# A change to a kernel

A Trainium2 kernel in Tile. Each change is traced through the code before it is run; then its result is given, and at the end why.

## The inputs

From the reference program:

~~~python
D_MODEL = 1024
BATCH = 1
SEQ = 512
DEPTH = 1
HEAD_DIM = 64
N_HEADS_A = 8
N_HEADS_B = 8
N_HEADS = N_HEADS_A + N_HEADS_B
D_A = N_HEADS_A * HEAD_DIM
D_B = N_HEADS_B * HEAD_DIM
D_MIX = D_A + D_B
N_IDX_HEADS = 4
IDX_DIM = 64
TOPK_MAX = 256
DIL_PATTERNS = ((128, 1), (512, 4), (2048, 16))
BLOCK = 128
N_BUCKETS = 32
MAX_DISTANCE = 128
EPS = 1e-6
SPLITS = (D_A, D_A, D_A, D_A, N_IDX_HEADS * IDX_DIM, IDX_DIM, N_IDX_HEADS, D_B, D_B, D_B, D_B)
D_IN = sum(SPLITS)
SSD_EXPAND = 2
SSD_D_INNER = SSD_EXPAND * D_MODEL
SSD_HEAD_DIM = 64
SSD_HEADS = SSD_D_INNER // SSD_HEAD_DIM
SSD_GROUPS = 4
SSD_HEADS_PER_GROUP = SSD_HEADS // SSD_GROUPS
SSD_STATE = 128
SSD_CONV = 4
SSD_CHUNK = 128
SSD_CONV_CH = SSD_D_INNER + 2 * SSD_GROUPS * SSD_STATE
SSD_DT_MIN = 0.001
SSD_DT_MAX = 0.1
DA_HEAD_DIM = 64
DA_HEADS = D_MODEL // (2 * DA_HEAD_DIM)
DA_V_DIM = 2 * DA_HEAD_DIM
DA_WIDTH = DA_HEADS * 2 * DA_HEAD_DIM
Q_BLOCK = 128
N_BRANCH = 2
D_FF = 2816
def setup_inputs(seed=0):
    out = dict(first_inputs(seed))
    for name, value in second_inputs(seed + 1).items():
        if name != "x":
            out[name + "_2"] = value
    return out
def setup_inputs(seed=0):
    import zlib
    import numpy as np
    out = dict(_drawn_inputs(seed))
    spreads = {}
    factors = {'norm_gain': 4.105,
     'rel_bias': 4.439,
     'q_norm_a': 8.0,
     'k_norm_a': 8.0,
     'q_norm_b': 8.0,
     'k_norm_b': 8.0,
     'gate_b_2': 64.0,
     'ssd_conv_b_2': 32.168,
     'ssd_D_2': 23.624,
     'da_lambda_q1_2': 64.0,
     'da_lambda_k1_2': 25.416,
     'da_lambda_q2_2': 168.808,
     'ffn2_post_g_2': 27.281,
     'ffn1_pre_g_2': 8.0,
     'ffn1_post_g_2': 8.0,
     'mix_pre_g_2': 7.894,
     'ssd_dt_bias_2': 6.747,
     'ssd_A_log_2': 8.0,
     'ssd_norm_g_2': 8.0,
     'da_subln_g_2': 8.0,
     'mix_post_g_2': 8.0,
     'ffn2_pre_g_2': 5.05}
    for name, (base, spread) in spreads.items():
        noise = np.random.default_rng([zlib.crc32(name.encode()), seed]).standard_normal(out[name].shape)
        drawn = base * np.exp(spread * noise) if base else spread * noise
        out[name] = __import__('jax').numpy.asarray(drawn.astype(out[name].dtype))
    for name, factor in factors.items():
        out[name] = (out[name] * factor).astype(out[name].dtype)
    return out
~~~

## The kernel

This version passes the check below. Parts that the changes do not touch are left out, as marked.

~~~python
import math
from contextlib import ExitStack
import numpy as np
import concourse.bass as bass
import concourse.tile as tile
from concourse import mybir
from concourse.masks import make_identity
F32 = mybir.dt.float32
F32R = mybir.dt.float32r
I32 = mybir.dt.int32
AF = mybir.ActivationFunctionType
ALU = mybir.AluOpType
PSUM = bass.MemoryType.PSUM
DRAM = bass.MemoryType.DRAM
P = 128
S = 512
NT = S // P
D = 1024
KD = D // P
EPS = 1e-6
BIG = 1e30
N_BUCKETS = 32
TOPK = 128
DIL_PATTERNS = ((128, 1), (512, 4), (2048, 16))
NREV = 640
HALVES = (slice(0, S // 2), slice(S // 2, S))
DT_ORDER = (7, 3, 2, 5, 4, 0, 1, 6)
def f(ap):
    return ap.bitcast(F32)
def merge(*streams):
    live = [[0, n, g] for g, n in streams if g is not None]
    while live:
        x = min(live, key=lambda x: x[0] / max(x[1], 1))
        try:
            next(x[2])
            x[0] += 1
        except StopIteration:
            live.remove(x)
def seq(*streams):
    def run():
        for g, _ in streams:
            yield from g
    return run(), sum(n for _, n in streams)
def take(gen, n):
    def run():
        for _ in range(n):
            next(gen, None)
            yield
    return run(), n
class Net:
    def __init__(self, ctx, tc, a):
        self.tc, self.nc, self.a = tc, tc.nc, a
        pool = lambda name, bufs, **k: ctx.enter_context(tc.tile_pool(name=name, bufs=bufs, **k))
# ... lines 54 to 63 left out
        self.idn = self.con.tile([P, P], F32, name="idn")
        make_identity(nc, self.idn)
        self.ones = self.con.tile([P, P], F32, name="ones")
        nc.vector.memset(self.ones, 1.0)
    def defer(self, n, fn):
        self.later.append([n, fn])
    def tick(self):
        for x in self.later:
            x[0] -= 1
        while self.later and self.later[0][0] <= 0:
            self.later.pop(0)[1]()
    def flush(self):
        while self.later:
            self.later.pop(0)[1]()
    def nm(self, s):
        self.n += 1
        return f"{s}_{self.n}"
    def U(self, name, dt=F32):
        return self.up.tile([P, S], dt, name=self.nm(name), tag="u")
    def st(self, name, n, dt=F32):
        assert n <= 32
        t = self.small.tile([P, 32], dt, name=self.nm(name), tag="st", bufs=40)
        return t[:, :n]
    BANKS = {"mm": 3, "s": 2, "t": 2, "o": 1}
    def bank(self, tag):
        return self.ps.tile([P, S], F32, name=self.nm("ps_" + tag), tag=tag, bufs=self.BANKS[tag])
    def dense_banks(self, n):
        out = []
        for _ in range(n):
            out.append(self.bank(self.dense[self.nd % len(self.dense)]))
            self.nd += 1
        return out
    def rsqrt(self, v, n, name):
        nc = self.nc
        y, t = self.st(name + "y", n), self.st(name + "t", n)
        yi = y.bitcast(I32)
        nc.vector.tensor_scalar(yi, v.bitcast(I32), 1, None, op0=ALU.logical_shift_right)
        nc.vector.tensor_scalar(yi, yi, -1, 0x5F3759DF, op0=ALU.mult, op1=ALU.add)
        for _ in range(3):
            nc.vector.scalar_tensor_tensor(t, y, -0.5, y, op0=ALU.mult, op1=ALU.mult)
            nc.vector.tensor_tensor(t, t, v, op=ALU.mult)
            nc.vector.scalar_tensor_tensor(y, t, 1.5, y, op0=ALU.add, op1=ALU.mult)
        return y
    def bcast_cols(self, col, b):
        for c in range(col.shape[1]):
            self.nc.tensor.matmul(b[:, c * P:(c + 1) * P], col[:, c:c + 1].to_broadcast([P, P]), self.idn,
                                  start=True, stop=True)
    def rstd_feat(self, sq, name):
        nc = self.nc
        n = sq.shape[1] // P
        p = self.bank("t")
        for c in range(n):
            nc.tensor.matmul(p[:, c:c + 1], sq[:, c * P:(c + 1) * P], self.ones[:, 0:1], start=True, stop=True)
        v = self.st(name + "v", n)
        nc.vector.tensor_scalar(v, p[:, :n], 1.0 / D, EPS, op0=ALU.mult, op1=ALU.add)
        return self.rsqrt(v, n, name)
    def split(self, src, name, scale=None, out=None):
        nc = self.nc
        hi, lo = out or (self.U(name + "h", F32R), self.U(name + "l", F32R))
        if scale is None:
            nc.scalar.copy(hi, src)
            nc.vector.tensor_tensor(lo, src, f(hi), op=ALU.subtract)
        else:
            nc.scalar.activation(hi, src, AF.Copy, scale=scale)
            nc.vector.scalar_tensor_tensor(lo, src, scale, f(hi), op0=ALU.mult, op1=ALU.subtract)
        return hi, lo
    def wload(self, W, k0, nk, c0, w):
        nc = self.nc
        view = lambda t: t.rearrange("p (k m) -> p k m", m=P if w <= P else 256)[:, :nk, :w]
        raw = view(self.wp.tile([P, 1024], F32, name=self.nm("wr"), tag="wr", bufs=5))
        hi = view(self.wp.tile([P, 1024], F32R, name=self.nm("wh"), tag="wh", bufs=4))
        lo = view(self.wp.tile([P, 1024], F32R, name=self.nm("wl"), tag="wl", bufs=4))
        src = W[k0 * P:(k0 + nk) * P, c0:c0 + w]
        nc.sync.dma_start(raw, src.rearrange("(k p) m -> p k m", p=P))
        nc.scalar.copy(hi, raw)
        nc.vector.tensor_tensor(lo, raw, f(hi), op=ALU.subtract)
        return [(hi[:, k], lo[:, k]) for k in range(nk)]
    def mm3(self, p, ah, al, bh, bl, first, last):
        nc = self.nc
        nc.tensor.matmul(p, ah, bh, start=first, stop=False)
        nc.tensor.matmul(p, ah, bl, start=False, stop=False)
        nc.tensor.matmul(p, al, bh, start=False, stop=last)
    def feat_group(self, jobs, xs, k0=0, order=None, halves=False):
        nk = len(xs)
        step = 8 if max(job[2] for job in jobs) <= P else 4
        cols = [(i, j, min(P, w - j)) for i, (_, _, w, _, _) in enumerate(jobs) for j in range(0, w, P)]
        order = order or tuple(range(nk))
        pieces = {}
        def sweep(cs):
            n = cs.stop - cs.start
            banks = self.dense_banks(len(cols))
            for x, kk in enumerate(order):
                c = kk // step
                if c not in pieces:
                    kc = c * step
                    pieces[c] = [self.wload(W, k0 + kc, min(step, nk - kc), c0, w) for W, c0, w, _, _ in jobs]
                for (i, j, m), b in zip(cols, banks):
                    wh, wl = pieces[c][i][kk % step]
                    self.mm3(b[:m, :n], wh[:, j:j + m], wl[:, j:j + m], *(z[:, cs] for z in xs[kk]),
                             kk == order[0], kk == order[-1])
                if x % 2:
                    self.tick()
                    yield
            for (i, j, m), b in zip(cols, banks):
                jobs[i][3](jobs[i][4] + j // P, b[:m, :n], cs)
            self.tick()
            yield
        if halves:
            return [(sweep(cs), nk // 2 + 1) for cs in HALVES]
        return sweep(slice(0, S)), nk // 2 + 1
    def feat(self, W, xs, c0, ncols, evac, k0=0, wide=1, order=None, first=0):
        groups = [self.feat_group([(W, c0 + cg + c, min(256, ncols - cg - c), evac, first + (cg + c) // P)
                                   for c in range(0, min(256 * wide, ncols - cg), 256)], xs, k0, order)
                  for cg in range(0, ncols, 256 * wide)]
        return seq(*groups)
    def tok(self, W, xs, c0, ncols, evac):
        nk = len(xs)
        def run():
            for cg in range(0, ncols, 256):
                ws = self.wload(W, 0, 4, c0 + cg, 256) + self.wload(W, 4, 4, c0 + cg, 256)
                for t in range(NT):
                    b = self.dense_banks(1)[0][:, :256]
                    for k in range(nk):
                        xh, xl = (z[:, t * P:(t + 1) * P] for z in xs[k])
                        self.mm3(b, xh, xl, *ws[k], k == 0, k == nk - 1)
                    evac(cg // 256, t, b)
                    self.tick()
                    yield
        return run(), ncols // 256 * NT
    def load_vectors(self):
# ... lines 194 to 196 left out
        for name in ("norm_gain", "ffn1_pre_g_2", "ffn1_post_g_2", "mix_pre_g_2", "gate_b_2", "ssd_conv_b_2",
                     "ssd_norm_g_2", "da_subln_g_2", "mix_post_g_2", "ffn2_pre_g_2", "ffn2_post_g_2"):
            k = a[name].shape[1] // P
            rows.append((a[name][0].rearrange("(k p) -> k p", p=P), n, k))
            self.cols[name] = (0, n, k)
            n += k
        conv = [(a["ssd_conv_w_2"][0, j].rearrange("(k p) -> k p", p=P), 24 * j, 24) for j in range(4)]
        self.vecs = []
        for i, rs in enumerate((rows, conv)):
            m = rs[-1][1] + rs[-1][2]
            raw = self.con.tile([P, P], F32, name=f"vraw{i}")
# ... lines 208 to 211 left out
            v = self.con.tile([P, m], F32, name=f"vec{i}")
            nc.vector.tensor_copy(v, t)
            self.vecs.append(v)
    def gvec(self, name):
        i, o, k = self.cols[name]
        return self.vecs[i][:, o:o + k]
    def silu_feat(self, psum, rb, name):
        nc = self.nc
        z, th = self.U(name + "z"), self.U(name + "t")
        nc.vector.scalar_tensor_tensor(z, psum, 0.5, rb, op0=ALU.mult, op1=ALU.mult)
        nc.scalar.activation(th, z, AF.Tanh)
        nc.vector.scalar_tensor_tensor(z, th, 1.0, z, op0=ALU.add, op1=ALU.mult)
        return z
    def probs(self, q, k, qb, toe, L, nmax, den):
        nc = self.nc
        nk = (qb + 1) * P
        s = self.bank("s")[:, :nk]
        nc.tensor.matmul(s, q[:, qb * P:(qb + 1) * P], k[:, :nk], start=True, stop=True)
        nc.vector.tensor_tensor_reduce(out=L, in0=s, in1=toe, scale=-1.0, scalar=3.0e38, op0=ALU.add, op1=ALU.min,
                                       accum_out=nmax)
        nc.scalar.activation(L, L, AF.Exp, bias=nmax, scale=-1.0, accum_out=den)
    def softmax_part(self, s, bias, L, nmax, den):
        nc = self.nc
        nc.vector.tensor_tensor_reduce(out=L, in0=s, in1=bias, scale=-1.0, scalar=3.0e38, op0=ALU.add, op1=ALU.min,
                                       accum_out=nmax)
        nc.scalar.activation(L, L, AF.Exp, bias=nmax, scale=-1.0, accum_out=den)
    def to_pt(self, L, qb, alt):
        nc = self.nc
        pt = self.U("pt")
        b = self.bank("t")
        for kb in range(qb + 1):
            nc.tensor.transpose(b[:, kb * P:(kb + 1) * P], L[:, kb * P:(kb + 1) * P], self.idn)
        nk = (qb + 1) * P
        (nc.scalar.copy if alt else nc.vector.tensor_copy)(pt[:, :nk], b[:, :nk])
        return pt
    def qk_norm_proj(self, xs, rcol, c0, name, gain=None):
# ... lines 248 to 250 left out
        def evac(cg, t, b):
# ... lines 252 to 258 left out
            sq = self.U(name + "sq")[:, :256]
            nc.gpsimd.tensor_tensor(sq, raw, raw, op=ALU.mult)
            nc.vector.tensor_reduce(raws["ssq"][:, t * 4:(t + 1) * 4], sq.rearrange("p (h d) -> p h d", d=64),
                                    axis=mybir.AxisListType.X, op=ALU.add)
# ... lines 263 to 267 left out
            for tt in range(NT):
                w = raws[tt].rearrange("p (h d) -> p h d", d=64)
                nc.gpsimd.tensor_tensor(w, w, r[:, tt * 4:(tt + 1) * 4].unsqueeze(2).to_broadcast([P, 4, 64]),
                                        op=ALU.mult)
            for j in range(2):
# ... lines 273 to 275 left out
                if gain is None:
                    nc.vector.tensor_copy(out[cg * 2 + j], tb)
                else:
                    nc.scalar.activation(out[cg * 2 + j], tb, AF.Copy, scale=gain)
        return out, self.tok(self.a["w_in"][0], xs, c0, 512, evac)
    def v_proj(self, W, xs, rcol, c0, ncols, name):
        nc = self.nc
        out = [[self.U(name) for _ in range(ncols // S)] for _ in range(NT)]
        def evac(cg, t, b):
            o = out[t][cg // 2][:, (cg % 2) * 256:(cg % 2 + 1) * 256]
            nc.scalar.activation(o, b, AF.Copy, scale=rcol[:, t:t + 1])
        return out, self.tok(W, xs, c0, ncols, evac)
    def load_x(self):
        nc, a = self.nc, self.a
        self.res = [self.U(f"res{i}") for i in range(KD)]
        ssq = self.st("xssq", 2 * NT)
        for c in range(NT):
            xt = [self.U(f"xt{h}") for h in range(2)]
            for h in range(2):
                (nc.sync if h else nc.scalar).dma_start(xt[h], a["x"][0, c * P:(c + 1) * P, h * S:(h + 1) * S])
            for g in range(2):
                p = self.bank("mm")
                for j in range(4):
                    nc.tensor.transpose(p[:, j * P:(j + 1) * P], xt[g][:, j * P:(j + 1) * P], self.idn)
                for j in range(4):
                    o, i = self.res[g * 4 + j][:, c * P:(c + 1) * P], p[:, j * P:(j + 1) * P]
                    (nc.vector.tensor_copy if j % 2 else nc.scalar.copy)(o, i)
                sq = self.U("xsq")
                nc.scalar.activation(sq, xt[g], AF.Square, accum_out=ssq[:, 2 * c + g:2 * c + g + 1])
# ... lines 305 to 309 left out
    def toeplitz(self):
        nc, a = self.nc, self.a
        rb = self.con.tile([N_BUCKETS, 16], F32, name="relb")
        nc.sync.dma_start(rb, a["rel_bias"])
        tv = self.dram.tile([16, NREV], F32, name="tv")
# ... lines 315 to 324 left out
        for g in (2, 3, 0, 1):
            t = self.dram.tile([4, P, NREV], F32, name=f"tvs{g}")
            src = bass.AP(tensor=tv.tensor, offset=tv.offset + g * 4 * NREV, ap=[[NREV, 4], [0, P], [1, NREV]])
            nc.sync.dma_start(t, src)
            self.tvs.append((g, t))
        self.tvs = dict(self.tvs)
    def toe(self, h, nk):
        t = self.up.tile([P, S], F32, name=self.nm("toe"), tag="toe", bufs=3)[:, :nk]
        tv = self.tvs[h // 4]
        src = bass.AP(tensor=tv.tensor, offset=tv.offset + (h % 4) * P * NREV + P - 1 + S - nk,
                      ap=[[NREV - 1, P], [1, nk]])
        self.nc.sync.dma_start(t, src)
        return t
    def index_scores(self, qi, ki, wt, scores):
        nc = self.nc
        def run():
            for qb in range(1, NT):
                nk = (qb + 1) * P
                sc = self.U(f"score{qb}")[:, :nk]
                for h in range(4):
# ... lines 345 to 349 left out
                    if h == 0:
                        nc.vector.tensor_scalar(sc, s, 0.0, w, op0=ALU.max, op1=ALU.mult)
                    else:
                        r = self.U("relu")[:, :nk]
                        nc.scalar.activation(r, s, AF.Relu)
                        nc.vector.scalar_tensor_tensor(sc, r, w, sc, op0=ALU.mult, op1=ALU.add)
                    yield
                nc.gpsimd.affine_select(out=sc[:, nk - P:], in_=sc[:, nk - P:], pattern=[[-1, P]], base=0,
                                        channel_multiplier=1, compare_op=ALU.is_ge, fill=-3.0e38)
                scores.append(sc)
        return run(), 12
    def topk(self, scores, masks):
        nc = self.nc
        def run():
            for qb in range(1, NT):
# ... lines 365 to 367 left out
                for it in range(TOPK // 8):
                    m8 = self.small.tile([P, 8], F32, name=self.nm("m8"), tag="m8", bufs=2)
# ... lines 370 to 375 left out
                nc.vector.tensor_scalar(mk, mk, 1.0, BIG, op0=ALU.subtract, op1=ALU.mult)
                masks.append(mk)
        return run(), 3 * TOPK // 8
    def attend(self, qT, kT, v, h0, masks, name, out):
# ... lines 380 to 382 left out
        def scores(u):
            qb, h = units[u]
            nk = (qb + 1) * P
            if h == 0:
                den[qb] = self.st(name + "den", 8), self.st(name + "nmx", 8)
            bm = self.toe(h0 + h, nk)
            if masks[qb] is not None:
                nc.gpsimd.tensor_tensor(bm, masks[qb], bm, op=ALU.add)
            L[u] = self.U(name + "p")[:, :nk]
            off = 64 * (h % 2)
            self.probs(qT[h // 2][off:off + 64], kT[h // 2][off:off + 64], qb, bm, L[u],
                       den[qb][1][:, h:h + 1], den[qb][0][:, h:h + 1])
        def transposes(u):
            pts[u] = self.to_pt(L.pop(u), units[u][0], u % 2)
        def values(u):
# ... lines 398 to 404 left out
            if h == 7:
                rden = self.st(name + "rd", 8)
                nc.vector.reciprocal(rden, den[qb][0])
                ot = self.U(name + "ot")
                nc.vector.tensor_tensor(ot.rearrange("p (h d) -> p h d", d=64), o[qb].rearrange("p (h d) -> p h d", d=64),
                                        rden.unsqueeze(2).to_broadcast([P, 8, 64]), op=ALU.mult)
                tb = self.bank("t")
                for j in range(4):
                    nc.tensor.transpose(tb[:, j * P:(j + 1) * P], ot[:, j * P:(j + 1) * P], self.idn)
                r = self.U(name + "oT")
                nc.scalar.copy(r, tb)
                out.append(r)
        def run():
            n = len(units)
            for i in range(n + 3):
                if i < n:
                    scores(i)
                if 0 <= i - 2 < n:
                    transposes(i - 2)
                if 0 <= i - 3 < n:
                    values(i - 3)
                yield
        return run(), len(units) + 3
    def gate_mix(self, oT, sz, name):
        out = []
        for j in range(4):
            m = self.U(name)
            for qb in range(NT):
                qs = slice(qb * P, (qb + 1) * P)
                self.nc.vector.tensor_tensor(m[:, qs], oT[qb][:, j * P:(j + 1) * P], sz[j][:, qs], op=ALU.mult)
            out.append(self.split(m, name))
        return out
    def keep_res(self):
        self.kept = self.dram.tile([D, S], F32, name=self.nm("kept"))
        for i in range(KD):
            self.nc.sync.dma_start(self.kept[i * P:(i + 1) * P], self.res[i])
        self.res = None
    def load_res(self):
        self.res = [self.U("res") for i in range(KD)]
        for i in range(KD):
            self.nc.sync.dma_start(self.res[i], self.kept[i * P:(i + 1) * P])
    def block1(self, after):
        nc, a = self.nc, self.a
        W = a["w_in"][0]
        rcol = self.load_x()
        self.load_vectors()
        ng = self.gvec("norm_gain")
        xs = [self.split(self.res[i], f"x{i}", ng[:, i:i + 1]) for i in range(KD)]
        self.keep_res()
        gq = {}
        for s in "ab":
            g = self.con.tile([P, 2], F32, name="gqk" + s)
            for j, n in enumerate(("q_norm_", "k_norm_")):
                for h in range(2):
                    nc.sync.dma_start(g[h * 64:(h + 1) * 64, j:j + 1], a[n + s][0].unsqueeze(1))
            o = self.con.tile([P, 1], F32, name="gq" + s)
            nc.vector.tensor_scalar(o, g[:, 0:1], g[:, 1:2], 0.125, op0=ALU.mult, op1=ALU.mult)
            gq[s] = o
        rb = self.U("rb")
        tb = self.bank("t")
        self.bcast_cols(rcol, tb)
        nc.scalar.copy(rb, tb)
        qi = [self.U("qi") for _ in range(2)]
        ki, wi = self.U("ki"), self.U("wi")
        def evac_ki(m, b, cs):
            nc.vector.tensor_tensor(ki[0:64], b[0:64], rb[0:64], op=ALU.mult)
            nc.vector.tensor_copy(ki[64:128], ki[0:64])
            nc.scalar.copy(wi[64:68], b[64:68])
        self.dense = ["mm", "mm", "mm", "s"]
        merge(self.feat_group([(W, 2048, 256, lambda m, b, cs: nc.scalar.copy(qi[m], b), 0),
                               (W, 2304, 68, evac_ki, 0)], xs))
        self.dense = ["mm"]
        self.toeplitz()
        tb = self.bank("t")
        for c in range(NT):
            nc.tensor.transpose(tb[:, c * 4:(c + 1) * 4], wi[64:68, c * P:(c + 1) * P], self.idn[64:68, 64:68])
        wt = self.con.tile([P, 16], F32, name="wt")
        nc.vector.tensor_copy(wt, tb[:, :16])
        masks, scores = [None], [None]
        kT, dk = self.qk_norm_proj(xs, rcol, 2884, "kb")
        qT, dq = self.qk_norm_proj(xs, rcol, 2372, "qb", gq["b"])
        v, dv = self.v_proj(W, xs, rcol, 3396, 512, "vb")
        merge(seq(dk, dq, dv), self.index_scores(qi, ki, wt, scores))
        ob, zb, oa, za = [], [None] * 4, [], [None] * 4
        kA, dk = self.qk_norm_proj(xs, rcol, 512, "ka")
        qA, dq = self.qk_norm_proj(xs, rcol, 0, "qa", gq["a"])
        vA, dv = self.v_proj(W, xs, rcol, 1024, 512, "va")
        merge(self.attend(qT, kT, v, 8, [None] * NT, "b", ob), seq(dk, dq, dv), self.topk(scores, masks))
        def z_proj(c0, out, name):
            return self.feat(W, xs, c0, 512, lambda m, b, cs: out.__setitem__(m, self.silu_feat(b, rb, name)))
        def add_res(m, b, cs):
            nc.vector.tensor_tensor(self.res[m][:, cs], self.res[m][:, cs], b, op=ALU.add)
        def w_out(oT, z, name, k0):
            def run():
                if k0:
                    self.load_res()
                ms = self.gate_mix(oT, z, name)
                yield from self.feat(a["w_out"][0], ms, 0, D, add_res, k0=k0)[0]
            return run(), 12
        merge(self.attend(qA, kA, vA, 0, masks, "a", oa),
              seq(z_proj(3908, zb, "zb"), z_proj(1536, za, "za"), w_out(ob, zb, "mb", 4)))
        ms = self.gate_mix(oa, za, "ma")
        merge(self.feat(a["w_out"][0], ms, 0, D - 256, add_res))
        self.leave(a["w_out"][0], ms, D - 256, add_res, after)
    def begin(self, g, name):
        self.pre = (self.gvec(g), name, [], self.U(name + "acc"))
        self.xs = self.pre[2]
        self.rcol, self.rb = self.st(name + "rc", NT), self.U(name + "rb")
    def chain(self, half, post=None):
        nc = self.nc
        cs = HALVES[half]
        gc, name, xs, acc = self.pre or (None, "", None, None)
        def parts():
            if post:
                ys, yacc, yname = post
                r = self.rstd_feat(yacc[:, cs], yname)
                pb = self.bank("t")[:, :S // 2]
                self.bcast_cols(r, pb)
                yield
            for m in range(KD):
                if post:
                    nc.vector.tensor_tensor(ys[m][:, cs], ys[m][:, cs], pb, op=ALU.mult)
                    (nc.gpsimd if m else nc.vector).tensor_tensor(self.res[m][:, cs], self.res[m][:, cs],
                                                                  ys[m][:, cs], op=ALU.add)
                if self.pre:
                    if half == 0:
                        xs.append((self.U(name + "xh", F32R), self.U(name + "xl", F32R)))
                    self.split(self.res[m][:, cs], name, gc[:, m:m + 1], [z[:, cs] for z in xs[m]])
                if m % 2:
                    yield
            if not self.pre:
                self.store(half)
        def rstd():
            for m in range(KD):
                if m == 0:
                    nc.scalar.activation(acc[:, cs], self.res[0][:, cs], AF.Square)
                else:
                    t = self.U(name + "sq")[:, cs]
                    nc.scalar.activation(t, self.res[m][:, cs], AF.Square)
                    nc.gpsimd.tensor_tensor(acc[:, cs], acc[:, cs], t, op=ALU.add)
            yield
            r = self.rstd_feat(acc[:, cs], name)
            nc.vector.tensor_copy(self.rcol[:, 2 * half:2 * half + 2], r)
            b = self.bank("t")[:, :S // 2]
            self.bcast_cols(r, b)
            nc.scalar.copy(self.rb[:, cs], b)
            if half:
                self.keep_res()
            yield
        return (parts(), 5 if post else 4), (rstd(), 2)
    def enter(self, W, c0, evac):
        first, second = self.pending
        A, B = self.feat_group([(W, c0, 256, evac, 0)], self.xs, halves=True)
        merge(take(A[0], 4), seq(second[0], first[1]))
        merge(seq(A, take(B[0], 4)), second[1])
        merge(B)
    def leave(self, W, xs, c0, evac, after, post=None):
        A, B = self.feat_group([(W, c0, D - c0, evac, c0 // P)], xs, halves=True)
        merge(A)
        if after:
            self.begin(*after)
        else:
            self.pre = None
        chains = [self.chain(half, post) for half in range(2)]
        merge(B, chains[0][0])
        self.pending = chains
    def postnorm(self, W, hs, g, coef, name, tail, after):
        nc = self.nc
        gc = self.gvec(g)
        self.load_res()
        acc = self.U(name + "acc")
        ys = []
        def evac(m, b, cs):
            if m == len(ys):
                ys.append(self.U(name + "y"))
            nc.vector.tensor_scalar(ys[m][:, cs], b, gc[:, m:m + 1], coef, op0=ALU.mult, op1=ALU.mult)
            if m == 0:
                nc.scalar.activation(acc[:, cs], b, AF.Square)
            else:
                t = self.U(name + "sq")[:, cs]
                nc.scalar.activation(t, b, AF.Square)
                nc.vector.tensor_tensor(acc[:, cs], acc[:, cs], t, op=ALU.add)
        merge(self.feat(W, hs, 0, D - tail, evac))
        self.leave(W, hs, D - tail, evac, after, (ys, acc, name))
    def ffn(self, pre, after):
        nc, a = self.nc, self.a
        xs, rb = self.xs, self.rb
        Wg, Wu = a[pre + "_w_gate_2"][0], a[pre + "_w_up_2"][0]
        hs = []
        gate = {}
        self.dense = ["mm", "mm", "mm", "s", "s", "o"]
        def evac_gate(m, b, cs):
            if cs.start == 0:
                gate[m] = self.U(pre + "g")
            t = gate[m][:, cs]
            nc.vector.tensor_tensor(t, b, rb[:, cs], op=ALU.mult)
            nc.scalar.activation(t, t, AF.Silu)
        def evac_up(m, b, cs):
            u = self.U(pre + "u")
            nc.vector.tensor_tensor(u, b, rb, op=ALU.mult)
            nc.gpsimd.tensor_tensor(u, u, gate.pop(m), op=ALU.mult)
            hs.append(self.split(u, pre + "h"))
        self.enter(Wg, 0, evac_gate)
        groups = [self.feat_group([(Wu, 0, 256, evac_up, 0)], xs)]
        for c in range(256, Wg.shape[1], 256):
            groups.append(self.feat_group([(Wg, c, 256, evac_gate, c // P), (Wu, c, 256, evac_up, c // P)], xs))
        merge(seq(*groups))
        self.postnorm(a[pre + "_w_down_2"][0], hs, pre + "_post_g_2", 0.5, pre, P, after)
    def lam(self, lam_init):
        nc, a = self.nc, self.a
        t = self.con.tile([P, 4, 64], F32, name="lamv")
        for i, n in enumerate(("q1", "k1", "q2", "k2")):
            v = a[f"da_lambda_{n}_2"]
            nc.sync.dma_start(t[:, i], bass.AP(tensor=v.tensor, offset=v.offset, ap=[[0, P], [1, 64]]))
        e = self.con.tile([P, 2], F32, name="lame")
        for i in range(2):
            nc.vector.tensor_tensor_reduce(out=t[:, 2 * i], in0=t[:, 2 * i], in1=t[:, 2 * i + 1], scale=1.0, scalar=0.0,
                                           op0=ALU.mult, op1=ALU.add, accum_out=e[:, i:i + 1])
        nc.scalar.activation(e, e, AF.Exp)
        lam = self.con.tile([P, 1], F32, name="lam")
        nc.vector.tensor_tensor(lam, e[:, 0:1], e[:, 1:2], op=ALU.subtract)
        nc.vector.tensor_scalar(lam, lam, lam_init, None, op0=ALU.add)
        return lam
    def stack_q(self, x, name):
        nc = self.nc
        q0, q1 = self.U(name + "s", F32R), self.U(name + "s", F32R)
        nc.scalar.copy(q0[0:64], x[0:64])
        nc.scalar.copy(q1[64:128], x[64:128])
        nc.vector.tensor_tensor(q0[64:128], x[0:64], f(q0[0:64]), op=ALU.subtract)
        nc.vector.tensor_tensor(q1[0:64], x[64:128], f(q1[64:128]), op=ALU.subtract)
        return q0, q1
    def stack_k(self, x, name):
        nc = self.nc
        k0, k1, lo = (self.U(name + "s", F32R) for _ in range(3))
        nc.scalar.copy(k0[0:64], x[0:64])
        nc.scalar.copy(k1[64:128], x[64:128])
        nc.scalar.copy(k0[64:128], x[0:64])
        nc.scalar.copy(k1[0:64], x[64:128])
        nc.gpsimd.tensor_tensor(lo[0:64], x[0:64], f(k0[0:64]), op=ALU.subtract)
        nc.gpsimd.tensor_tensor(lo[64:128], x[64:128], f(k1[64:128]), op=ALU.subtract)
        return k0, k1, lo
    def qk(self, s, q, k, i, qs, nk):
        hs = slice(64 * i, 64 * i + 64)
        self.nc.tensor.matmul(s, q[i][:, qs], k[i][:, :nk], start=True, stop=False)
        self.nc.tensor.matmul(s, q[i][hs, qs], k[2][hs, :nk], start=False, stop=True)
    def diff_attention(self, q, k, v, lam, lam_init, da):
        nc = self.nc
        dist = self.U("dist")
        nc.gpsimd.iota(dist, pattern=[[-1, S]], base=S - P, channel_multiplier=1, allow_small_or_imprecise_dtypes=True)
        nc.gpsimd.affine_select(out=dist, in_=dist, pattern=[[-1, S]], base=S - P, channel_multiplier=1,
                                compare_op=ALU.is_ge, fill=1.0e33)
        sub = self.con.tile([P, 1], F32, name="subg")
        nc.vector.tensor_scalar(sub, self.gvec("da_subln_g_2"), 1.0 - lam_init, None, op0=ALU.mult)
        units = [(h, qb) for h in range(8) for qb in range(NT)]
        A, pts, o, oc, ssq, toes = {}, {}, {}, {}, {}, {}
        lags = {}
        def scores(u):
            h, qb = units[u]
            nk = (qb + 1) * P
            if qb == 0:
                toes[h] = self.U("toe")
                nc.gpsimd.tensor_scalar(toes[h], dist, -(2.0 ** -(h + 1)), None, op0=ALU.mult)
            L = [self.U("dp")[:, :nk] for _ in range(2)]
            nmax, den = self.st("dmx", 2), self.st("dden", 2)
            for i in range(2):
                s = self.bank("s")[:, :nk]
                self.qk(s, q[h], k[h], i, slice(qb * P, (qb + 1) * P), nk)
                self.softmax_part(s, toes[h][:, S - nk:], L[i], nmax[:, i:i + 1], den[:, i:i + 1])
            A[u] = L, den
        def weights(u):
            (L0, L1), den = A[u]
            nc.vector.reciprocal(den, den)
            nc.vector.tensor_tensor(den[:, 1:2], den[:, 1:2], lam, op=ALU.mult)
            nc.gpsimd.tensor_tensor(L1, L1, den[:, 1:2].to_broadcast(L1.shape), op=ALU.mult)
        def combine(u):
            (L0, L1), den = A[u]
            nc.vector.scalar_tensor_tensor(L0, L0, den[:, 0:1], L1, op0=ALU.mult, op1=ALU.subtract)
# ... lines 682 to 696 left out
        def squares(h):
            oc[h] = self.U("doc")
            nc.vector.tensor_scalar(oc[h], o.pop(h), -(2.0 ** 71), 2.0 ** 71, op0=ALU.max, op1=ALU.min)
            if h % 2 == 0:
                ssq[h] = self.st("dssq", 2 * NT)
            sq = self.U("dsq")
            for i in range(NT):
                n = h % 2 * NT + i
                nc.scalar.activation(sq[:, i * P:(i + 1) * P], oc[h][:, i * P:(i + 1) * P], AF.Square,
                                     scale=2.0 ** -40, accum_out=ssq[h - h % 2][:, n:n + 1])
        def norm(h):
            n = 2 * NT
            w, ok = self.st("dv", n), self.st("dok", n)
            s = ssq.pop(h)
            nc.vector.tensor_scalar(w, s, 1.0 / P, EPS * 2.0 ** -80, op0=ALU.mult, op1=ALU.add)
            nc.vector.tensor_scalar(ok, s, 2.0 ** 48, 2.0 ** -40, op0=ALU.is_lt, op1=ALU.mult)
            r = self.rsqrt(w, n, "d")
            nc.vector.tensor_tensor(r, r, ok, op=ALU.mult)
            for i in range(2):
                x = oc[h + i].rearrange("p (q e) -> p q e", e=P)
                nc.gpsimd.tensor_tensor(x, x, r[:, i * NT:(i + 1) * NT].unsqueeze(2).to_broadcast([P, NT, P]),
                                        op=ALU.mult)
        def finish(h):
            tb = self.bank("t")
            x = oc.pop(h)
            for qb in range(NT):
                nc.tensor.transpose(tb[:, qb * P:(qb + 1) * P], x[:, qb * P:(qb + 1) * P], self.idn)
            da.append(self.split(tb, "da", sub))
        n = len(units)
        def run():
# ... lines 727 to 741 left out
    def conv_silu(self, m, psum, rb, out):
        nc = self.nc
        x, y, th = self.U("cx"), self.U("cy"), self.U("cth")
        nc.vector.tensor_tensor(x, psum, rb, op=ALU.mult)
        tap = lambda j: self.cw[:, 24 * j + m:24 * j + m + 1]
        nc.scalar.activation(y, x, AF.Identity, scale=tap(3), bias=self.cb[:, m:m + 1])
        for j in range(1, 4):
            nc.vector.scalar_tensor_tensor(y[:, j:], x[:, :S - j], tap(3 - j), y[:, j:], op0=ALU.mult, op1=ALU.add)
        nc.scalar.activation(th, y, AF.Tanh)
        nc.vector.scalar_tensor_tensor(out, th, 1.0, y, op0=ALU.add, op1=ALU.mult)
    def row_bc(self, name, n):
        v = self.a[name]
        t = self.con.tile([P, n], F32, name=name + "_bc")
        self.nc.sync.dma_start(t, bass.AP(tensor=v.tensor, offset=v.offset, ap=[[0, P], [1, n]]))
        return t
    def ssd_decays(self, W, xs, rb):
        nc, a = self.nc, self.a
        con = lambda n: self.con.tile([P, P], F32, name=n)
        bias = self.con.tile([32, 1], F32, name="dtb")
        nc.sync.dma_start(bias, a["ssd_dt_bias_2"].rearrange("a h -> h a"))
        raw = self.U("dtraw")
        def evac(m, b, cs):
            nc.vector.tensor_tensor(raw[:32], b, rb[:32], op=ALU.mult)
            nc.vector.tensor_scalar(raw[:32], raw[:32], bias, None, op0=ALU.add)
        yield from self.feat(W, xs, 5120, 32, evac, order=DT_ORDER)[0]
# ... lines 767 to 804 left out
        self.acd = self.dram.tile([P, P], F32, name="acd")
# ... lines 806 to 810 left out
        last, self.cmask = self.U("last")[:, :P], con("cmask")
        nc.gpsimd.memset(last, 1.0)
        nc.gpsimd.affine_select(out=last, in_=last, pattern=[[0, P]], base=-(P - 1), channel_multiplier=1,
                                compare_op=ALU.is_ge, fill=0.0)
        nc.gpsimd.memset(self.cmask, 0.0)
        nc.gpsimd.affine_select(out=self.cmask, in_=self.cmask, pattern=[[1, P]], base=0, channel_multiplier=-1,
                                compare_op=ALU.is_ge, fill=-BIG)
        b = self.bank("s")[:, :P]
# ... lines 819 to 824 left out
        nc.vector.tensor_tensor(self.ddt, self.ddt, self.dt, op=ALU.mult)
    def ssd_inputs(self, g, W, xs, rcolh, rb, pre):
        nc = self.nc
        pre["xt"] = [None] * 4
        def turned(x, put):
            def fn():
                tb = self.bank("t")
                for c in range(NT):
                    nc.tensor.transpose(tb[:, c * P:(c + 1) * P], x[:, c * P:(c + 1) * P], self.idn)
                t = self.U("xt")
                nc.scalar.copy(t, tb)
                put(t)
            self.defer(2, fn)
        def evac_x(m, b, cs):
            xT = self.U("xT")
            self.conv_silu(g * 4 + m, b, rb, xT)
            turned(xT, lambda t: pre["xt"].__setitem__(m, t))
        def evac_b(m, b, cs):
            pre["BT"] = self.U("BT")
            self.conv_silu(16 + g, b, rb, pre["BT"])
            turned(pre["BT"], lambda t: pre.__setitem__("Bt", t))
        def evac_c(m, b, cs):
            pre["CT"] = self.U("CT")
            self.conv_silu(20 + g, b, rb, pre["CT"])
        pre["sz"] = [None] * NT
        def evac_z(cg, t, b):
            if cg == 0:
                pre["sz"][t] = self.U("sz")
            o = pre["sz"][t][:, cg * 256:(cg + 1) * 256]
            th = self.U("zth")[:, :256]
            nc.scalar.activation(o, b, AF.Copy, scale=rcolh[:, t:t + 1])
            nc.scalar.activation(th, b, AF.Tanh, scale=rcolh[:, t:t + 1])
            nc.vector.scalar_tensor_tensor(o, th, 1.0, o, op0=ALU.add, op1=ALU.mult)
        return (self.feat_group([(W, 4096 + g * P, P, evac_b, 0), (W, 4608 + g * P, P, evac_c, 0)], xs),
                self.feat(W, xs, 2048 + g * S, S, evac_x), self.tok(W, xs, g * S, S, evac_z))
    def ssd_group(self, g, pre, out):
# ... lines 861 to 865 left out
        st = {"prev": None}
        ys, Ms, xts = [], {}, pre["xt"]
        ssq = self.st("yssq", NT)
        BT, CT, Bt, sz = pre["BT"], pre["CT"], pre["Bt"], pre["sz"]
        def decays(c, i):
            E = self.U("E").rearrange("p (h l) -> p h l", l=P)
            src = bass.AP(tensor=self.acd.tensor, offset=self.acd.offset + (c * 32 + h0 + 4 * i) * P,
                          ap=[[0, P], [P, 4], [1, P]])
            nc.sync.dma_start(E, src)
            nc.gpsimd.tensor_tensor(E, E, self.cmask.unsqueeze(1).to_broadcast([P, 4, P]), op=ALU.add)
            for e in range(4):
                nc.scalar.activation(E[:, e], E[:, e], AF.Exp, bias=heads(self.nac, c, 1, 4 * i + e))
            for e in range(4):
                nc.vector.scalar_tensor_tensor(E[:, e], E[:, e], heads(self.dt, c, 1, 4 * i + e),
                                               st["cb"][:, c * P:(c + 1) * P], op0=ALU.mult, op1=ALU.mult)
            Ms[c, i] = E
        def chunk(c):
            cs = slice(c * P, (c + 1) * P)
            if c < NT - 1:
                Xd = self.U("Xd")
                for m in range(4):
                    nc.gpsimd.tensor_tensor(v3(Xd[:, m * P:(m + 1) * P]), v3(xts[m][:, cs]),
                                            bc(heads(self.ddt, c, 2, 2 * m), 2), op=ALU.mult)
            XD = self.U("XD")
            for m in range(4):
                nc.gpsimd.tensor_tensor(v3(XD[:, m * P:(m + 1) * P]), v3(xts[m][:, cs]),
                                        bc(self.dsk[:, h0 + 2 * m:h0 + 2 * m + 2], 2), op=ALU.mult)
            yd = self.bank("s")
# ... lines 894 to 896 left out
            y = self.U("y")
            ys.append(y)
            nc.vector.tensor_tensor(y, yd, XD, op=ALU.add)
            yield
            if c > 0:
# ... lines 902 to 904 left out
                nc.vector.tensor_tensor(v3(t), v3(yo), bc(heads(self.eac, c)), op=ALU.mult)
                nc.gpsimd.tensor_tensor(y, y, t, op=ALU.add)
                yield
            if c < NT - 1:
# ... lines 909 to 911 left out
                if st["prev"] is None:
                    nc.scalar.copy(new, so)
                else:
                    t = self.U("pd")
                    nc.gpsimd.tensor_tensor(v3(t), v3(st["prev"]), bc(heads(self.cdec, c)), op=ALU.mult)
                    nc.vector.tensor_tensor(new, so, t, op=ALU.add)
                st["prev"] = new
                yield
        def gated(c):
            nc.gpsimd.tensor_tensor(ys[c], ys[c], sz[c], op=ALU.mult)
            nc.scalar.activation(self.U("ysq"), ys[c], AF.Square, accum_out=ssq[:, c:c + 1])
        def run():
# ... lines 924 to 939 left out
        def tail():
# ... lines 941 to 947 left out
            yield
            ng = self.gvec("ssd_norm_g_2")
            for m in range(4):
                tb = self.bank("t")
                for c in range(NT):
                    nc.tensor.transpose(tb[:, c * P:(c + 1) * P], ys[c][:, m * P:(m + 1) * P], self.idn)
                out.append(self.split(tb, "yk", ng[:, g * 4 + m:g * 4 + m + 1]))
                yield
        return (run(), 12), (tail(), 6)
    def mixer(self, after):
        nc, a = self.nc, self.a
        W = a["w_in_2"][0]
        lam_init = 0.8 - 0.6 * math.exp(0.0)
        xs, rb, rcol = self.xs, self.rb, self.rcol
        q, k, v, da = {}, {}, [[None] * 2 for _ in range(NT)], []
        half_k = {}
        def evac_k(m, b, cs):
            if cs.start == 0:
                half_k[m] = self.U("kT")
            nc.vector.tensor_tensor(half_k[m][:, cs], b, rb[:, cs], op=ALU.mult)
            if cs.stop == S:
                x = half_k.pop(m)
                self.defer(1, lambda: k.__setitem__(m, self.stack_k(x, "k")))
        def evac_q(m, b, cs):
            x = self.U("qT")
            nc.vector.scalar_tensor_tensor(x, b, 0.125, rb, op0=ALU.mult, op1=ALU.mult)
            self.defer(1, lambda: q.__setitem__(m, self.stack_q(x, "q")))
        def v_pair(j):
            def evac(cg, t, b):
                if j % 2 == 0:
                    v[t][j // 2] = self.U("v")
                o = v[t][j // 2][:, j % 2 * 256:(j % 2 + 1) * 256]
                nc.scalar.activation(o, b, AF.Copy, scale=rcol[:, t:t + 1])
            return self.tok(W, xs, 7200 + 256 * j, 256, evac)
        def q_pair(j):
            return self.feat(W, xs, 5152 + 256 * j, 256, evac_q, first=2 * j)
        def qkv_pair(j):
            return seq(self.feat(W, xs, 6176 + 256 * j, 256, evac_k, first=2 * j), q_pair(j), v_pair(j))
        self.enter(W, 6176, evac_k)
        rcolh = self.con.tile([P, NT], F32, name="rcolh")
        nc.vector.tensor_scalar(rcolh, rcol, 0.5, None, op0=ALU.mult)
        gbh = self.con.tile([P, 16], F32, name="gbh")
        nc.vector.tensor_scalar(gbh, self.gvec("gate_b_2"), 0.5, None, op0=ALU.mult)
        self.cw = self.con.tile([P, 96], F32, name="cwh")
        nc.vector.tensor_scalar(self.cw, self.vecs[1], 0.5, None, op0=ALU.mult)
        self.cb = self.con.tile([P, 24], F32, name="cbh")
        nc.vector.tensor_scalar(self.cb, self.gvec("ssd_conv_b_2"), 0.5, None, op0=ALU.mult)
        self.dsk = self.row_bc("ssd_D_2", 32)
        lam = self.lam(lam_init)
        merge(seq(q_pair(0), v_pair(0)))
        self.flush()
        self.dense = ["mm"]
        def gates(i, m0, n, th):
            def evac(m, b, cs):
                t = self.U("gate")
                nc.vector.tensor_tensor(t, b, rb, op=ALU.mult)
                nc.scalar.activation(t, t, AF.Tanh, scale=0.5, bias=gbh[:, i * 8 + m:i * 8 + m + 1])
                th.append(t)
            return self.feat(W, xs, 8224 + i * D + m0 * P, n * P, evac, first=m0)
        th0, th1 = [], []
        pres = [{} for _ in range(4)]
        ins = [self.ssd_inputs(g, W, xs, rcolh, rb, pres[g]) for g in range(4)]
        attention, n = self.diff_attention(q, k, v, lam, lam_init, da)
        fill = [[qkv_pair(1), (self.ssd_decays(W, xs, rb), 5), ins[0][0]], [qkv_pair(2), ins[0][1]],
                [qkv_pair(3), gates(1, 0, 4, th1)], [gates(1, 4, 4, th1)]]
        for j in range(4):
            merge(take(attention, 8), seq(*fill[j]))
            self.flush()
        merge((attention, n - 32), ins[0][2])
        def evac_att(m, b, cs):
            nc.vector.scalar_tensor_tensor(th1[m], th1[m], 1.0, b, op0=ALU.add, op1=ALU.mult)
        ysd, ms = [None] * KD, []
        yks = [[] for _ in range(4)]
        def branch(g):
            def evac(m, b, cs):
                if g == 0:
                    ysd[m] = self.U("ysd")
                    nc.scalar.copy(ysd[m], b)
                    return
                nc.vector.tensor_tensor(ysd[m], ysd[m], b, op=ALU.add)
                if g == 3:
                    nc.vector.scalar_tensor_tensor(ysd[m], th0[m], 1.0, ysd[m], op0=ALU.add, op1=ALU.mult)
                    nc.gpsimd.tensor_tensor(ysd[m], ysd[m], th1[m], op=ALU.add)
                    ms.append(self.split(ysd[m], "mg", 0.5))
            return self.feat(a["ssd_w_branch_2"][0], yks[g], 0, D, evac, k0=g * 4)
        att = self.feat(a["da_w_branch_2"][0], da, 0, D, evac_att)
        groups = [self.ssd_group(0, pres[0], yks[0])]
        merge(groups[0][0], seq(att, *ins[1][:2]))
        self.flush()
        for g in range(1, 4):
            groups.append(self.ssd_group(g, pres[g], yks[g]))
            merge(groups[g - 1][1], take(groups[g][0][0], 2), ins[g][2])
            merge((groups[g][0][0], 10), seq(branch(g - 1), *(ins[g + 1][:2] if g < 3 else [gates(0, 0, 4, th0)])))
            self.flush()
        merge(groups[3][1], gates(0, 4, 4, th0))
        merge(branch(3))
        self.dense = ["mm", "mm", "mm", "s", "s", "o"]
        self.postnorm(a["w_out_2"][0], ms, "mix_post_g_2", 1.0, "mo", 256, after)
    def store(self, half):
        nc = self.nc
        for c in range(2 * half, 2 * half + 2):
            for g in range(2):
                b = self.bank("mm")
                for j in range(4):
                    nc.tensor.transpose(b[:, j * P:(j + 1) * P], self.res[g * 4 + j][:, c * P:(c + 1) * P], self.idn)
                o = self.U("out")
                (nc.scalar.copy if g else nc.vector.tensor_copy)(o, b)
                nc.sync.dma_start(self.out[0, c * P:(c + 1) * P, g * S:(g + 1) * S], o)
def _bucket(dist):
    d = np.maximum(dist, 0)
    df = np.maximum(d, 1).astype(np.float32)
    me = N_BUCKETS // 2
    large = me + (np.log(df / np.float32(me)) / np.float32(math.log(128 / me))
                  * np.float32(N_BUCKETS - me)).astype(np.int32)
    return np.where(d < me, d, np.minimum(large, N_BUCKETS - 1))
def constants():
    dist = S - 1 - np.arange(NREV)
    onehot = (np.arange(N_BUCKETS)[:, None] == _bucket(dist)[None]).astype(np.float32)
    mult = sum(((dist >= 0) & (dist % d == 0) & (dist <= w)).astype(np.float32) for w, d in DIL_PATTERNS)
    addc = np.empty((16, NREV), np.float32)
    addc[:8] = np.where(dist >= 0, 0.0, -BIG)
    addc[8:] = np.where(mult > 0, np.log(np.maximum(mult, 1)), -BIG)
    return {"c_onehot": onehot, "c_addc": addc}
BLOCKS = (("ffn1_pre_g_2", "ffn1"), ("mix_pre_g_2", "mix"), ("ffn2_pre_g_2", "ffn2"))
def body(tc, a, out, stages=4):
    with ExitStack() as ctx:
        net = Net(ctx, tc, a)
        net.out = out
        after = lambda i: BLOCKS[i - 1] if stages > i else None
        net.block1(after(1))
        if stages > 1:
            net.ffn("ffn1", after(2))
        if stages > 2:
            net.mixer(after(3))
        if stages > 3:
            net.ffn("ffn2", None)
        merge(net.pending[1][0])
_INS = ["x", "norm_gain", "w_in", "w_out", "rel_bias", "q_norm_a", "k_norm_a", "q_norm_b", "k_norm_b", "ffn1_pre_g_2",
        "ffn1_w_gate_2", "ffn1_w_up_2", "ffn1_w_down_2", "ffn1_post_g_2", "mix_pre_g_2", "w_in_2", "gate_b_2",
        "ssd_conv_w_2", "ssd_conv_b_2", "ssd_dt_bias_2", "ssd_A_log_2", "ssd_D_2", "ssd_norm_g_2", "ssd_w_branch_2",
        "da_lambda_q1_2", "da_lambda_k1_2", "da_lambda_q2_2", "da_lambda_k2_2", "da_subln_g_2", "da_w_branch_2",
        "w_out_2", "mix_post_g_2", "ffn2_pre_g_2", "ffn2_w_gate_2", "ffn2_w_up_2", "ffn2_w_down_2", "ffn2_post_g_2"]
_OUTS = [((1, S, D), "float32")]
def kernel(**inputs):
    import concourse.bacc as _bacc
    import concourse.tile as _tile
    from concourse.bass_utils import run_bass_kernel_spmd as _run
    nc = _bacc.Bacc("TRN2", target_bir_lowering=False, num_devices=1)
    arrays, args = {}, {}
    ins = {n: np.ascontiguousarray(inputs[n]) for n in _INS}
    ins.update(constants())
    for name, x in ins.items():
        arrays[f"in_{name}_dram"] = x
        args[name] = nc.dram_tensor(f"in_{name}_dram", x.shape, mybir.dt.from_np(x.dtype), kind="ExternalInput").ap()
    out = nc.dram_tensor("out_0_dram", _OUTS[0][0], F32, kind="ExternalOutput").ap()
    with _tile.TileContext(nc) as tc:
        body(tc, args, out)
    r = _run(nc, [arrays], core_ids=[0])
    return r.results[0]["out_0_dram"]
~~~

## The check

Each version is built for the chip and then run in the instruction-level simulator with its race detector on. The run must end, and the outputs must be finite and agree with the reference within bounds. A version can fail by a data race, a semaphore race, a deadlock, NaN or inf, wrong values, a read of memory that it has not written, or a refusal by the build. The simulator fills memory that was never written with NaN and refuses most reads of bytes that still belong to an earlier tile. Tile gives a tile its slot at its first write; tiles of one tag take their slots in the order in which the code first writes them, while other ready work may be reordered; a deadlock over slots is found when the kernel is built. The race detector takes semaphore waits and drains, with what follows from them, as order. Queue order serves between TensorE's matmuls and transposes, except in the row-tile case below; on another engine it does not order a compute instruction's write after an earlier compute instruction's read, whatever the distance. It also counts as data races, when nothing orders them, two engines on one PSUM bank and 32-partition quadrant, reads included; two matmuls from different row tiles of one tiling mode into one bank and quadrant; and two Pool instructions in which different Q7 cores both read or both write the same 16 partitions, the cores being counted from each operand's start partition. A wait on an engine's compute instruction covers its earlier compute instructions. Most reads of SBUF or PSUM bytes last written under another tensor's name are refused, padding included.

## Change 1, to the kernel above

~~~diff
--- before.py
+++ after.py
@@ -524,7 +524,7 @@
             for m in range(KD):
                 if post:
                     nc.vector.tensor_tensor(ys[m][:, cs], ys[m][:, cs], pb, op=ALU.mult)
-                    (nc.gpsimd if m else nc.vector).tensor_tensor(self.res[m][:, cs], self.res[m][:, cs],
+                    (nc.gpsimd if m % 2 else nc.vector).tensor_tensor(self.res[m][:, cs], self.res[m][:, cs],
                                                                   ys[m][:, cs], op=ALU.add)
                 if self.pre:
                     if half == 0:
@@ -541,7 +541,7 @@
                 else:
                     t = self.U(name + "sq")[:, cs]
                     nc.scalar.activation(t, self.res[m][:, cs], AF.Square)
-                    nc.gpsimd.tensor_tensor(acc[:, cs], acc[:, cs], t, op=ALU.add)
+                    (nc.vector if half else nc.gpsimd).tensor_tensor(acc[:, cs], acc[:, cs], t, op=ALU.add)
             yield
             r = self.rstd_feat(acc[:, cs], name)
             nc.vector.tensor_copy(self.rcol[:, 2 * half:2 * half + 2], r)
@@ -553,10 +553,12 @@
             yield
         return (parts(), 5 if post else 4), (rstd(), 2)
     def enter(self, W, c0, evac):
-        first, second = self.pending
+        (parts0, rstd0), (parts1, rstd1) = self.pending
         A, B = self.feat_group([(W, c0, 256, evac, 0)], self.xs, halves=True)
-        merge(take(A[0], 4), seq(second[0], first[1]))
-        merge(seq(A, take(B[0], 4)), second[1])
+        merge(take(A[0], 1))
+        merge(take(parts1[0], 1))
+        merge(take(A[0], 3), parts0, seq(parts1, rstd0))
+        merge(seq(A, take(B[0], 4)), rstd1)
         merge(B)
     def leave(self, W, xs, c0, evac, after, post=None):
         A, B = self.feat_group([(W, c0, D - c0, evac, c0 // P)], xs, halves=True)
@@ -565,9 +567,9 @@
             self.begin(*after)
         else:
             self.pre = None
-        chains = [self.chain(half, post) for half in range(2)]
-        merge(B, chains[0][0])
-        self.pending = chains
+        self.pending = [self.chain(half, post) for half in range(2)]
+        merge(take(B[0], B[1] - 1), take(self.pending[0][0][0], 3))
+        merge(B)
     def postnorm(self, W, hs, g, coef, name, tail, after):
         nc = self.nc
         gc = self.gvec(g)
@@ -1081,7 +1083,8 @@
             net.mixer(after(3))
         if stages > 3:
             net.ffn("ffn2", None)
-        merge(net.pending[1][0])
+        for parts, _ in net.pending:
+            merge(parts)
 _INS = ["x", "norm_gain", "w_in", "w_out", "rel_bias", "q_norm_a", "k_norm_a", "q_norm_b", "k_norm_b", "ffn1_pre_g_2",
         "ffn1_w_gate_2", "ffn1_w_up_2", "ffn1_w_down_2", "ffn1_post_g_2", "mix_pre_g_2", "w_in_2", "gate_b_2",
         "ssd_conv_w_2", "ssd_conv_b_2", "ssd_dt_bias_2", "ssd_A_log_2", "ssd_D_2", "ssd_norm_g_2", "ssd_w_branch_2",
~~~

### Trace

1. The diff, in order.
   - `parts`: the adds into `self.res[m]` for m = 2, 4 and 6 move from Pool to Vector. SBUF only.
   - `rstd`: for half 1 the running sum into `acc` moves from Pool to Vector. SBUF only.
   - `enter`: the pending chains are unpacked. A is advanced once, `parts1` once, then `take(A[0], 3)`, `parts0` and `seq(parts1, rstd0)` are merged. Touches `xs`, `rb`, `rcol`, `res`, the dense banks and tag "t".
   - `leave`: only three steps of `parts0` run beside B; the rest is left to `enter`.
   - `body`: both pending `parts` are drained at the end.

2. Engine moves. `self.res[m]`, `ys[m]`, `acc` and `t` are full-height F32 SBUF tiles, legal on either engine. Half 1's `acc[:, cs]` is first written by `nc.scalar.activation(acc[:, cs], self.res[0][:, cs], AF.Square)` at m = 0, and the Vector adds follow through the same tile, so Tile's dependency tracking supplies the waits. Closed.

3. `leave` out of block1, where `post` is None. `ms` has 4 entries, so `feat_group` gives B a count of 4 // 2 + 1 = 3, and `take(B[0], 2)` runs beside `take(parts0, 3)`. With no `post`, `parts` yields only on `if m % 2: yield`, that is after m = 1, 3, 5 and 7. Three calls therefore end after m = 5. Half 0 of the residual is final by then, since `merge(A)` precedes. Reading `res` here is sound.

4. What has `xs` received at that point? `begin` sets `self.pre = (..., [], ...)` and `self.xs = self.pre[2]`, an empty list. Only `if half == 0: xs.append(...)` grows it, once per m. After m = 5 it holds 6 entries, not 8. `merge(B)` adds none. In the earlier code `merge(B, chains[0][0])` ran all of `parts0`, so the list had 8 entries before `enter`.

5. Does `enter` need the full length at once? It calls `self.feat_group([(W, c0, 256, evac, 0)], self.xs, halves=True)` before any more of `parts0` runs. `feat_group` is an ordinary function; only the nested `sweep` is a generator. So `nk = len(xs)` and `order = order or tuple(range(nk))` execute at the call. For ffn1 that fixes `nk` = 6 and `order` = (0, ..., 5). Later appends do not change either. `step` is 4, and the second piece loads `min(4, 6 - 4)` = 2 k tiles. The contraction over D = 1024 stops at 768, with `kk == order[-1]` true at 5. Columns 0..255 of the gate product would lack k = 6 and 7: finite but wrong values.

6. A second consequence concerns the number of yields. With 8 entries A yields at x = 1, 3, 5, 7 and then after evacuation, so 1 + 3 steps stop just before the evacuation. With 6 entries the yields are x = 1, 3, 5, then evacuation: the fourth step is the evacuation itself. Does it run before `rb` is written?

7. The merge by hand for ffn1. Before it, A has done x = 0, 1 and `parts1` has done m = 0, 1. Streams: A of 3, `parts0` of 4, `seq` of 4 + 2 = 6.
   - A: x = 2, 3, progress 1/3. `parts0`: m = 6, 7, progress 1/4. `seq`: `parts1` m = 2, 3, progress 1/6.
   - `seq`: m = 4, 5, progress 2/6. `parts0` then ends and is removed.
   - A and `seq` tie at 1/3; `min` returns the first, A: x = 4, 5, progress 2/3.
   - `seq`: m = 6, 7, progress 3/6. `seq` again: `parts1` ends, `rstd0` does its squares and reaches its first `yield`, progress 4/6.
   - 2/3 ties with 4/6, so A goes: its loop is finished and it calls `evac_gate`.

   `evac_gate` issues `nc.vector.tensor_tensor(t, b, rb[:, cs], op=ALU.mult)` with `cs` = 0:256.

8. Who has written `rb` by then? `begin` makes `self.rb = self.U(name + "rb")`, and `ffn` takes `rb = self.rb`. Its sole printed writer is `nc.scalar.copy(self.rb[:, cs], b)`, after the first `yield` of `rstd`. `rstd0` is stopped at that yield, and `rstd1` has not begun. The block1 local named `rb` is a different tile. So the traced order has a read of `rb`, under its own name, before any write of it. Tile derives RAW order from earlier accesses; a later writer only becomes a WAR successor of this read. No semaphore can give it the right data, and the tile does not even have a slot from a first write.

9. The case with `post`, for ffn1 into mixer: `parts` yields once after `pb`, then after m = 1 and 3, so `xs` has 4 entries and `nk` = 4. A yields at x = 1, 3, then evacuation, all within 1 + 3 steps. Here too the evacuation is early, but it comes later in the program.

10. Tag "t" with two `pb` banks open: the first writes run p0, pb0, p1, pb1 over two slots. p1 is released after its evacuation into `v`, so pb1 takes that slot while pb0 is live. `rstd0` starts only after `parts1`, and `parts0` has no steps left by then. No cycle appears in the printed lines.

11. End of the kernel: with `after` None, `self.pre` is None, so each `parts` ends in `store(half)`; the loop in `body` finishes half 0 before half 1. That holds. The slot count of tag "u" is set in `__init__`, which is left out, so no sum is formed.

12. Weighing. Two faults follow from `len(xs)` taken while `xs` is partly filled: the truncated contraction (wrong values) and the read of `rb` before its first write. The read comes first, in ffn1's first evacuation, and is fixed by program order on every schedule. The truncation would show only at the final comparison. Whether the builder itself objects to a tile read with no earlier write is not shown; the described failure is a read of memory never written. The forecast is a failure of that kind.

Verdict before the run: it reads memory that it has not written, or goes out of bounds (chance of passing: 3 in 100).

### Result

The version read memory that it had not written, or went out of bounds.

~~~text
RuntimeError: Attempt to read data for sbuf tensor ffn1rb_900_4189 (id: 655) accessed memory that's potentially conflicting with
  - pt_851_3933 (line 82, 
~~~

## Trying a fix

Steps 5 to 8 found it: the message's ffn1rb_900_4189 (id 655) is the unwritten self.rb, and pt_851_3933 is the tile named beside it before the text is cut. A repair must give xs all KD entries before feat_group takes len(xs), in both entries.

~~~diff
--- before.py
+++ after.py
@@ -515,4 +515,6 @@
         cs = HALVES[half]
         gc, name, xs, acc = self.pre or (None, "", None, None)
+        if self.pre and half == 0:
+            xs.extend((self.U(name + "xh", F32R), self.U(name + "xl", F32R)) for _ in range(KD))
         def parts():
             if post:
@@ -528,6 +530,4 @@
                                                                   ys[m][:, cs], op=ALU.add)
                 if self.pre:
-                    if half == 0:
-                        xs.append((self.U(name + "xh", F32R), self.U(name + "xl", F32R)))
                     self.split(self.res[m][:, cs], name, gc[:, m:m + 1], [z[:, cs] for z in xs[m]])
                 if m % 2:
~~~

With eight entries, A stops after x = 7 and evacuates only after rstd0 has written half 0 of rb. Recounting both merges puts every split before the matmul that reads it, including m = 6 and 7. Slots still go by first write, so early tile calls reserve nothing. What remains open is tag u, whose slot count is left out, and the two t slots with both pb banks live; neither shows a cycle in the printed lines. Chance of passing: 85 in 100.

The patched version passed the check.

The run confirms that the version passes with eight entries present at each `feat_group` call. It does not test the count apart from the missing write, and the patched version was not run on a chip. The patch cures the fault and leaves the change's merges to stand. "in both entries" is wrong: `enter` runs three times, for ffn1, the mixer and ffn2. No other printed place needs mending.

## Why change 1 failed

The rule comes from the code: `feat_group` is an ordinary function, so it takes `len(xs)` at the call, and a later write cannot feed an earlier read. Before the change, `merge(B, chains[0][0])` in `leave` ran all of the half 0 `parts` first. A chip would be harmed too (not run): by program order the gate is multiplied by foreign bytes, and two of eight k tiles are dropped.

The trace in hindsight. The forecast was right. Steps 5 to 8 decided it and hold on a recount, as do the four entries in step 9. Step 12 left open whether the builder would object; the message is about reading data, so the build accepted it. Step 11 rested on left-out lines for the slots of tag "u" and formed no sum; the patched version passes with them as they are. The second fault named, the contraction cut to 768, is absent from the patched version, where `len(xs)` is 8 at the call. It shows in no run, since the read stopped the first one before any comparison.

To carry over. When a change moves generator steps across a call that takes `len()` of a list those steps fill, work out the length at the call, then recount which step of each consumer reaches its evacuation and whether its operands are written by then.
